# A change to a kernel

A Trainium2 kernel in Tile for eight cores. Each change is traced through the code before it is run; then its result is given, and at the end why.

## The inputs

From the reference program:

~~~python
D_MODEL = 1024
BATCH = 1
SEQ = 256
DEPTH = 2
HEAD_DIM = 64
N_MIX_HEADS = 12
SWA_KV_HEADS = 3
SWA_WINDOW = 128
DIL_GROUPS = ((128, 1), (512, 4), (2048, 16))
DIL_HEADS = 4
MAX_DIL = 16
N_MEM = 256
MEM_HEADS = 4
BLOCK = 128
N_BUCKETS = 32
MAX_DISTANCE = 2048
D_FF = 3584
N_EXPERTS = 8
TOP_K = 2
EPS = 1e-5
NEG = -1e30
SWA_IN = N_MIX_HEADS * HEAD_DIM + 2 * SWA_KV_HEADS * HEAD_DIM + MEM_HEADS * HEAD_DIM
DIL_IN = len(DIL_GROUPS) * 3 * DIL_HEADS * HEAD_DIM + MEM_HEADS * HEAD_DIM
SWA_CAT = N_MIX_HEADS * HEAD_DIM + MEM_HEADS * HEAD_DIM
DIL_CAT = DIL_HEADS * HEAD_DIM + MEM_HEADS * HEAD_DIM
kernel_name = "hybrid_swa_sink_dilated_moe_trunk"
_drawn_inputs = setup_float32
def setup_float32(seed: int = 0) -> dict:
    key = jax.random.key(0)
    ks = iter(jax.random.split(key, 32))
    f32 = jnp.float32
    n_even, n_odd = (DEPTH + 1) // 2, DEPTH // 2
    def nrm(shape, scale):
        return jax.random.normal(next(ks), shape, f32) * scale
    def gain(shape):
        return 1.0 + nrm(shape, 0.02)
    d = D_MODEL
    return {
        "x": nrm((BATCH, SEQ, d), 1.0),
        "mem": nrm((BATCH, N_MEM, d), 1.0),
        "rel_bias_table": nrm((N_BUCKETS, N_MIX_HEADS), 0.2),
        "mem_norm": gain((d,)),
        "norm_mix": gain((DEPTH, d)),
        "norm_ffn": gain((DEPTH, d)),
        "final_norm": gain((d,)),
        "swa_w_in": nrm((n_even, d, SWA_IN), d ** -0.5),
        "swa_sinks": nrm((n_even, N_MIX_HEADS), 0.5),
        "swa_w_mem_kv": nrm((n_even, d, 2 * MEM_HEADS * HEAD_DIM), d ** -0.5),
        "swa_w_out": nrm((n_even, SWA_CAT, d), SWA_CAT ** -0.5),
        "dil_w_in": nrm((n_odd, d, DIL_IN), d ** -0.5),
        "dil_w_mem_kv": nrm((n_odd, d, 2 * MEM_HEADS * HEAD_DIM), d ** -0.5),
        "dil_w_out": nrm((n_odd, DIL_CAT, d), DIL_CAT ** -0.5),
        "ffn_gate": nrm((n_even, d, D_FF), d ** -0.5),
        "ffn_up": nrm((n_even, d, D_FF), d ** -0.5),
        "ffn_down": nrm((n_even, D_FF, d), D_FF ** -0.5),
        "router": nrm((n_odd, d, N_EXPERTS), d ** -0.5),
        "moe_gate": nrm((n_odd, N_EXPERTS, d, D_FF), d ** -0.5),
        "moe_up": nrm((n_odd, N_EXPERTS, d, D_FF), d ** -0.5),
        "moe_down": nrm((n_odd, N_EXPERTS, D_FF, d), D_FF ** -0.5),
    }
def setup_float32(seed=0):
    import zlib
    import numpy as np
    out = dict(_drawn_inputs(seed))
    spreads = {}
    factors = {'mem_norm': 6.672,
     'norm_mix': 5.164,
     'final_norm': 7.513,
     'swa_sinks': 6.37,
     'norm_ffn': 3.579}
    for name, (base, spread) in spreads.items():
        noise = np.random.default_rng([zlib.crc32(name.encode()), seed]).standard_normal(out[name].shape)
        drawn = base * np.exp(spread * noise) if base else spread * noise
        out[name] = __import__('jax').numpy.asarray(drawn.astype(out[name].dtype))
    for name, factor in factors.items():
        out[name] = (out[name] * factor).astype(out[name].dtype)
    return out
def setup_inputs():
    return {k: jnp.asarray(v).astype(jnp.bfloat16) for k, v in setup_float32(0).items()}
~~~

## The kernel

This version passes the check below. Parts that the changes do not touch are left out, as marked.

~~~python
import math
import numpy as np
import concourse.bass as bass
import concourse.tile as tile
from concourse import mybir
BF = mybir.dt.bfloat16
H = mybir.dt.float16
F32 = mybir.dt.float32
I32 = mybir.dt.int32
ACT = mybir.ActivationFunctionType
ALU = mybir.AluOpType
AX = mybir.AxisListType
NEG = -1e30
EPS = 1e-5
D = 1024
S = 256
FF = 3584
C8 = ("core_a", "core_b", "hbm")
def input_shard_spec():
    return {
        "swa_w_out": (None, None, C8),
        "dil_w_out": (None, None, C8),
        "ffn_gate": (None, None, C8),
        "ffn_up": (None, None, C8),
        "ffn_down": (None, C8, None),
        "moe_gate": (None, C8, None, None),
        "moe_up": (None, C8, None, None),
        "moe_down": (None, C8, None, None),
    }
def t5_bucket_np(d):
    d = np.maximum(np.asarray(d), 0)
    ratio = np.maximum(d, 1).astype(np.float32) / np.float32(16)
    large = 16 + (np.log(ratio) / np.float32(math.log(2048 / 16)) * np.float32(16)).astype(np.int32)
    return np.where(d < 16, d, np.minimum(large, 31))
# ... lines 35 to 51 left out
def kernel(tc: tile.TileContext, ins: dict, outs: list) -> None:
    import ml_dtypes
    nc = tc.nc
    G = [list(range(8))]
    bf16 = ml_dtypes.bfloat16
    A = {k: v for k, v in ins.items()}
# ... lines 58 to 79 left out
    with ExitStack() as es:
        pers = es.enter_context(tc.sbuf_pool(name="pers", bufs=1))
        wk = es.enter_context(tc.sbuf_pool(name="wk", bufs=1))
# ... lines 83 to 86 left out
        def T(pool, shape, dt=BF, name=None, **k):
            return pool.tile(shape, dt, name=name, **k)
        def kload(dst, src, eng=None):
            (eng or nc.sync).dma_start(out=dst, in_=src)
        def sload(dst, src):
            for i in range(2):
                kload(dst[:, 4 * i : 4 * i + 4], src[:, 4 * i : 4 * i + 4])
        es.enter_context(tc.manual_schedule())
        xm = T(big, [128, 4, D], name="xm", tag="S0")
        def tload(i, src):
            for t in range(2):
                kload(xm[:, i + t], src.rearrange("(t p) d -> p t d", p=128)[:, t])
# ... lines 99 to 110 left out
        identf_t = T(pers, [128, 128], F32, name="identf")
        identh_t = T(pers, [128, 128], H, name="identh")
        iota_t = T(pers, [128, 256], H, name="iota")
        identf, identh, iota = identf_t[:], identh_t[:], iota_t[:]
        def fill(n):
            ps = pp.tile([128, 256], F32, name="fill", tag="pp")
            for _ in range(n):
                nc.tensor.matmul(ps[:], zero[:, 0:128], zero[:, 0:256], start=True, stop=True, skip_group_check=True)
        scr = T(pers, [128, 2], F32, name="scr")
        nc.vector.tensor_copy(scr[:, 0:1], zero[:, bass.ds(dv_b * 128, 1)])
        wps = pp.tile([128, 256], F32, name="fill", tag="pp")
# ... lines 122 to 180 left out
        MG, MU, MD = [], [], []
        tags = ["S%d" % i for i in (10, 11, 12, 13, 14, 15, 16, 17, 0, 1, 2, 3, 4, 5, 6, 7, 8, 9, 10, 11, 12)]
        def load_chunk(n):
            if n < 14:
                lst, src, nm, i = (MG, mg, "MG", n // 2) if n % 2 == 0 else (MU, mu, "MU", n // 2)
                t_ = T(big, [128, 8, 512], name="%s%d" % (nm, i), tag=tags[n])
                for k in range(8):
                    kload(t_[:, k], src[:, k, i * 512 : i * 512 + 512])
            else:
                i = n - 14
                lst = MD
                t_ = T(big, [128, 16, 256], name="MD%d" % i, tag=tags[n])
                for b in range(0, 16, 2):
                    q, k = divmod(16 * i + b, 28)
                    w = 1 if (i, b) == (6, 14) else 2
                    for c in range(0, 2, w):
                        kload(t_[:, b + c : b + c + w], md[:, k + c : k + c + w, q * 256 : q * 256 + 256])
            lst.append(t_)
# ... lines 199 to 214 left out
        evA = evZ[:, :, 0:128].bitcast(H)
        evB = evZ[:, :, 0:128].bitcast(BF)
        evP = T(wk, [128, 8, 128], F32, name="evP")
        evO = evP[:].bitcast(H)
        evS = [T(wk, [128, 8, 2], F32, name="evS%d" % i) for i in range(2)]
        evS4 = T(wk, [128, 8, 6], F32, name="evS4")
# ... lines 221 to 224 left out
        cc = es.enter_context(tc.collective(replica_groups=G, shared_outs=[t[:] for t in shared], sems=14))
        semi = iter(cc.sems)
        def bcast(dst, src, pat, rearr=False):
            s = next(semi)
            kw = {"rearrange": pat} if rearr else {"repeat": pat}
            inc = cc.remote_dma_broadcast_einops(dst, src, remote_sem=s, **kw)
            return lambda: cc.wait_inc(s, inc, acquire=[dst])
# ... lines 232 to 243 left out
        gps_ = pp.tile([128, 16], F32, name="gps0", tag="pp")
# ... lines 245 to 248 left out
        nc.vector.tensor_copy(identf, ident)
        nc.vector.tensor_copy(identh, ident)
        ssrc = A["swa_sinks"].rearrange("o (g f) -> o g f", f=4)[:, :, bass.ds(gq_p, 1)].rearrange("o g f -> o (g f)")
        kload(sinkb[:, 0:3], ssrc.to_broadcast([128, 3]), nc.gpsimd)
        nc.gpsimd.memset(Wkm[:, :, 0, :], 0.0)
        nc.gpsimd.memset(biasT[:, :, 3, :], 0.0)
        nc.gpsimd.memset(Wkm[:, :, 2, :], 0.0)
        def act_table(func):
            nc.scalar.activation(junk[:], zero[:, 0:1], func)
        junk = T(pers, [128, 1], F32, name="junk")
        act_table(ACT.Exp)
        def prep_evac(hh, src, gcol, ks):
            for k in ks:
                ps = pp.tile([128, 256], BF, name="tp", tag="pp")
                for t in range(2):
                    nc.tensor.transpose(ps[:, t * 128 : t * 128 + 128], src[:, t, k * 128 : k * 128 + 128], ident)
                nc.scalar.activation(hh[:, 0, k, :], ps[:], ACT.Copy, scale=gcol[:, k : k + 1])
                nc.vector.scalar_tensor_tensor(hh[:, 1, k, :], ps[:], gcol[:, k : k + 1], hh[:, 0, k, :], ALU.mult, ALU.subtract)
        sqt = T(early, [128, D], name="sq", tag="sq")
        def square(src, t, ss):
            nc.scalar.activation(sqt[:], src[:, t, :], ACT.Square, scale=1.0 / 32, accum_out=ss[:, t : t + 1])
        def rstd(ss_ap, nm, eps=True):
            rcol = T(pers, [128, 2], F32, name=nm + "rc")
            if eps:
                nc.vector.tensor_scalar(rcol[:], ss_ap, EPS, None, ALU.add)
            nc.gpsimd.tensor_tensor(rcol[:], rcol[:] if eps else ss_ap, mhalf[:], ALU.pow)
            return rcol
        def rowb(rcol, nm):
            ps = pp.tile([128, 2, 128], F32, name="rb", tag="pp")
            for t in range(2):
                nc.tensor.matmul(ps[:, t, :], rcol[:, t : t + 1].to_broadcast([128, 128]), identf, start=True, stop=True, skip_group_check=True)
            Rb = T(pers, [128, 256], F32, name=nm + "Rb", tag="Rb", bufs=2)
            nc.vector.tensor_copy(Rb[:], ps[:].rearrange("p t q -> p (t q)"))
            return Rb
        def clear(ps, n):
            nc.tensor.matmul(ps, ident, zero[:, 0:n], start=True, stop=False, skip_group_check=True)
        def proj_banks(two):
            o = {}
            for nm, w in (("k", 256), ("q", 128), ("v", 192)):
                if not two and nm != "v":
                    o[nm] = [pp.tile([128, w], F32, name="%sps%d" % (nm, j), tag="pp")[:] for j in range(2)]
                    continue
                o[nm] = pp.tile([128, 2, w], F32, name=nm + "ps", tag="pp")
                if two and nm != "v":
                    clear(o[nm][:].rearrange("p j c -> p (j c)"), 2 * w)
            return o
        def row(o, j):
            return o[j] if isinstance(o, list) else o[:, j]
# ... lines 297 to 309 left out
        def evac_k(l, o, Rb):
            for j in range(2):
                n = 128 if j == 0 else 64
                nc.vector.tensor_tensor(kT[l][0:n, j, :], row(o["k"], j)[0:n], Rb[0:n, :], ALU.mult)
        def evac_q(l, o, Rb):
            for j in range(2):
                for h in range(2):
                    r = slice(64 * h, 64 * h + 64)
                    nc.vector.scalar_tensor_tensor(qT[l][r, 2 * j + h, :], row(o["q"], j)[r], 0.125, Rb[r, bass.ds(dv_b * 128, 128)], ALU.mult, ALU.mult)
        def evac_v(l, o, rcol):
            for t in range(2):
                src = o["v"][:, t].rearrange("p (g e) -> p g e", g=3)
                if l:
                    nc.scalar.activation(Vp[l][:, t, 0:3, 0:64], src, ACT.Copy, scale=rcol[:, t : t + 1])
                    continue
                src = src.rearrange("p g (e h) -> p h g e", h=2)
                for h in range(2):
                    nc.scalar.activation(Vp0[h][:, t, 0:480].rearrange("p (g c) -> p g c", g=3)[:, :, 0:32], src[:, h], ACT.Copy, scale=rcol[:, t : t + 1])
        class Mixer:
            def __init__(self, l):
                self.l = l
                self.S = [pp.tile([128, 2, 256], F32, name="S%d" % j, tag="pp") for j in range(2)]
                self.mx, self.ng, self.den, self.sk = (T(early, [128, 4], F32, name="%s%d" % (n, l)) for n in ("mx", "ng", "den", "sk"))
                self.P = T(early, [128, 4, 256], H, name="P%d" % l, tag="P")
                self.dgs = T(early, [128, 4, 128], H, name="dgs%d" % l, tag="dgs")
                self.PT = T(early, [128, 4, 2, 128], H, name="PT%d" % l, tag="PT")
                self.oT = T(early, [128, 2 - l, 128], H, name="oT%d" % l, tag="oT")
            def scores(self, j):
                l = self.l
                nc.tensor.matmul(self.S[j][:].rearrange("p h k -> p (h k)"), flip, biasT[:, l, 2 * j : 2 * j + 2, :].rearrange("p h k -> p (h k)"), start=True, stop=False, skip_group_check=True)
                for h in range(2):
                    nc.tensor.matmul(self.S[j][:, h, :], qT[l][:, 2 * j + h, :], kT[l][:, j, :], start=False, stop=True, skip_group_check=True)
            def maxes(self, j):
                c = slice(2 * j, 2 * j + 2)
                nc.vector.tensor_reduce(self.mx[:, c], self.S[j][:], AX.X, ALU.max)
                if self.l == 0:
                    nc.vector.scalar_tensor_tensor(self.ng[:, c], self.mx[:, c], -1.0, nsink[:, c], ALU.mult, ALU.min)
                    nc.vector.tensor_tensor(self.sk[:, c], sinkb[:, c], self.ng[:, c], ALU.add)
            def exps(self, j):
                for u in (2 * j, 2 * j + 1):
                    nc.scalar.activation(self.P[:, u, :], self.S[j][:, u % 2, :], ACT.Exp, bias=self.ng[:, u : u + 1], accum_out=self.den[:, u : u + 1])
                    if self.l == 0 and u % 2 == 0:
                        c = slice(2 * j, 2 * j + 2)
                        nc.scalar.activation(self.sk[:, c], self.sk[:, c], ACT.Exp)
            def norm(self, j):
                c = slice(2 * j, 2 * j + 2)
                nc.vector.tensor_tensor(self.den[:, c], self.den[:, c], self.sk[:, c], ALU.add)
                nc.vector.reciprocal(self.den[:, c], self.den[:, c])
                for u in (2 * j, 2 * j + 1):
                    nc.vector.tensor_scalar(self.dgs[:, u], identh, self.den[:, u : u + 1], None, ALU.mult)
            def transp(self, u):
                ps = pp.tile([128, 2, 128], F32, name="ptp", tag="pp")
                for t in range(2):
                    nc.tensor.matmul(ps[:, t, :], self.P[:, u, t * 128 : t * 128 + 128], self.dgs[:, u if self.l == 0 or u == 3 else 0], start=True, stop=True, skip_group_check=True)
                if u % 2 == 0:
                    nc.vector.tensor_copy(self.PT[:, u], ps[:])
                else:
                    nc.scalar.copy(self.PT[:, u], ps[:])
            def av0(self, ps, units):
                for h in range(2):
                    for u in units:
                        for t in range(2):
                            nc.tensor.matmul(ps[h][:], Vp0[h][:, t, u * 128 : u * 128 + 128], self.PT[:, u, t, :], start=(u == 0 and t == 0), stop=(u == 3 and t == 1), skip_group_check=True)
            def av(self, j, units):
                l = 1
                ps = pp.tile([128, 128], F32, name="ops", tag="pp")
                mm = [(u, t) for u in units for t in range(2)]
                for i, (u, t) in enumerate(mm):
                    st = u * 128 if u < 3 else u * 128 - 64
                    nc.tensor.matmul(ps[:], Vp[l][:, t].rearrange("p u e -> p (u e)")[:, st : st + 128], self.PT[:, u, t, :], start=(i == 0), stop=(i == len(mm) - 1))
                nc.vector.tensor_copy(self.oT[:, j, :], ps[:])
# ... lines 381 to 392 left out
        bps = pp.tile([6, 512], F32, name="bps", tag="pp")
# ... lines 394 to 397 left out
        def bias_load(l):
            for g in range(3):
                b = brow[3 * l + g : 3 * l + g + 1, 128:384]
                src = bass.AP(tensor=b.tensor, offset=b.offset, ap=[list(b.ap[0]), [1, 128], [1, 256]])
                kload(biasT[:, l, g, :], src, nc.gpsimd)
# ... lines 403 to 421 left out
        oh8 = T(pers, [128, 8], F32, name="oh8")
        kload(oh8[:], e8_d[bass.ds(gq, 1), :].to_broadcast([128, 8]), nc.gpsimd)
        rowf = T(early, [1, 128], name="rowf")
        fsrc = A["final_norm"].rearrange("(q s e) -> s q e", q=4, s=8)[bass.ds(gq, 1)]
        kload(rowf[:].rearrange("p (q e) -> p q e", q=4), fsrc, nc.gpsimd)
        def mem_k(ps, l, parts, last):
            for i in parts:
                for k in range(8):
                    nc.tensor.matmul(ps[:], Wkm[:, k, 2 * l : 2 * l + 2, :].rearrange("p g e -> p (g e)"), mT[:, i, k, :], start=(k == 0 and i == 0), stop=(k == 7 and i == last))
# ... lines 431 to 435 left out
        km = pp.tile([128, 256], F32, name="kmps", tag="pp")
# ... lines 437 to 439 left out
        def mem_v(t):
            ps = pp.tile([128, 128], F32, name="vmps", tag="pp")
            for k in range(8):
                nc.tensor.matmul(ps[:], mT[:, 0, k, t * 128 : t * 128 + 128], Wvm[:, k].rearrange("p l e -> p (l e)"), start=(k == 0), stop=(k == 7))
            src = ps[:, 0:64].rearrange("p (e h) -> p h e", h=2)
            for h in range(2):
                nc.scalar.activation(Vp0[h][:, t, 480:512], src[:, h], ACT.Copy, scale=rm[:, t : t + 1])
            vps.append(ps)
# ... lines 448 to 460 left out
        ops = [pp.tile([128, 128], F32, name="ops", tag="pp") for _ in range(2)]
# ... lines 462 to 464 left out
        nc.scalar.copy(m0.oT[:, 1], ops[1][:])
        w_o0 = bcast(evO, m0.oT[:].rearrange("p j q -> p (j q)"), "R p c -> S p R c")
        act_table(ACT.Silu)
        for t in range(2):
            nc.scalar.activation(vm[:, t, 1, :], vps[t][:, 64:128], ACT.Copy, scale=rm[:, t : t + 1])
        km = pp.tile([128, 256], F32, name="kmps", tag="pp")
        mem_k(km, 1, (0,), 0)
        nc.vector.tensor_tensor(kT[1][64:128, 1, :], km[64:128, :], Rm[64:128, :], ALU.mult)
        hres = pres.tile([128, 256], F32, name="hres")
# ... lines 474 to 477 left out
        gps_ = pp.tile([128, 139], F32, name="gps1", tag="pp")
# ... lines 479 to 482 left out
        nc.vector.tensor_copy(gcols[:], gps_[:, 0:11])
        gfin = T(pers, [128, 128], name="gfin")
        nc.vector.tensor_copy(gfin[:], gps_[:, 11:139])
        rtf = T(pers, [128, 8], F32, name="rtf")
        nc.gpsimd.tensor_copy(rtf[:], rt[:])
# ... lines 488 to 495 left out
        fill(8)
        ev = evO.rearrange("p (q b) (j s) -> p j q b s", b=2, j=2)
        w_o0()
        for j in range(2):
            for q in range(4):
                nc.tensor.matmul(hres[:].rearrange("p (b s) -> p b s", b=2), Wo0[:, q, j, :], ev[:, j, q], start=False, stop=(j == 1 and q == 3), skip_group_check=True)
        def send_h(gcol, evs, nm):
# ... lines 503 to 506 left out
            ps = pp.tile([128, 2], F32, name="ssp", tag="pp")
# ... lines 508 to 510 left out
            nc.vector.tensor_scalar(st[:], ps[:], EPS / 8, None, ALU.add)
            w_s = bcast(evs[:], st[:], "R p c -> S p R c")
            w_h = bcast(evA, hg[:], "R p c -> S p R c")
            fill(14)
            def stats():
                w_s()
                ss = T(pers, [128, 2], F32, name=nm + "ss")
                nc.vector.tensor_reduce(ss[:], evs[:].rearrange("p r c -> p c r"), AX.X, ALU.add)
                return rstd(ss[:], nm, eps=False)
# ... lines 520 to 524 left out
        def gate_up(j):
            n = 2 if j < 3 else 1
            pss = [pp.tile([128, 256], F32, name="gu_f", tag="pp") for _ in range(n)]
            for w, ps in enumerate(pss):
                for k in range(8):
                    W = Wgu[k // 4][:, k % 4]
                    lhs = W[:, w * 512 + j * 128 : w * 512 + j * 128 + 128] if j < 3 else W[:, 384:512]
                    nc.tensor.matmul(ps[:], lhs, evA[:, k, :], start=(k == 0), stop=(k == 7))
            return (pss[0], pss[1], 128, 0) if j < 3 else (pss[0], pss[0], 64, 64)
        def swiglu(j, gp, up, n, o):
            gs = T(wk, [128, 256], F32, name="gs", tag="gs", bufs=2)
            nc.vector.tensor_tensor(gs[0:n], gp[0:n], R1[0:n, :], ALU.mult)
            sg = T(wk, [128, 256], F32, name="sg", tag="sg", bufs=2)
            nc.scalar.activation(sg[0:n], gs[0:n], ACT.Silu)
            us = T(wk, [128, 256], F32, name="us", tag="us", bufs=2)
            nc.vector.tensor_tensor(us[0:n], up[o : o + n], sg[0:n], ALU.mult)
            (nc.gpsimd if j != 2 else nc.vector).tensor_tensor(acts[0:n, j], us[0:n], R1[0:n, :], ALU.mult)
        for j in (3, 0, 1, 2):
            swiglu(j, *gate_up(j))
        act_table(ACT.Exp)
        yf = T(wk, [128, 8, 256], H, name="yf", tag="yf")
        dps = [pp.tile([128, 2, 256], F32, name="dps", tag="pp") for _ in range(4)]
        for j in (3, 0, 1):
            n = 64 if j == 3 else 128
            for r in range(8):
                nc.tensor.matmul(dps[r // 2][:, r % 2, :], Wd[0:n, j, r * 128 : r * 128 + 128], acts[0:n, j], start=(j == 3 and r % 2 == 0), stop=False, skip_group_check=True)
        for r in range(8):
            nc.tensor.matmul(dps[r // 2][:, r % 2, :], Wd[:, 2, r * 128 : r * 128 + 128], acts[:, 2], start=False, stop=True, skip_group_check=True)
            if r % 2:
                if r % 4 == 1:
                    nc.vector.tensor_copy(yf[:, r - 1 : r + 1], dps[r // 2][:])
                else:
                    nc.scalar.copy(yf[:, r - 1 : r + 1], dps[r // 2][:])
        w_y = bcast(evO, yf[:], "R p S c -> S p R c", rearr=True)
        for n in range(13, 16):
            load_chunk(n)
        fill(20)
        w_y()
        for r in range(8):
            nc.tensor.matmul(hres[:], identh, evO[:, r], start=False, stop=(r == 7), skip_group_check=True)
        w_h, stats = send_h(gff[:, 2:3], evS[1], "d")
        r2 = stats()
        R2 = rowb(r2, "d")
        w_h()
        o1 = proj_banks(False)
        proj(o1, "k", evA, Wk1)
        evac_k(1, o1, R2)
        proj(o1, "q", evA, Wq1)
        evac_q(1, o1, R2)
        m1 = Mixer(1)
        for j in range(2):
            m1.scores(j)
            m1.maxes(j)
        proj(o1, "v", evA, Wv1)
        m3 = T(early, [128, 1], F32, name="m3")
        nc.vector.tensor_reduce(m3[:], m1.mx[:, 0:3], AX.X, ALU.max)
        nc.vector.tensor_scalar(m1.ng[:, 0:3], m3[:].to_broadcast([128, 3]), -1.0, None, ALU.mult)
        nc.vector.tensor_scalar(m1.ng[:, 3:4], m1.mx[:, 3:4], -1.0, None, ALU.mult)
        nc.scalar.activation(m1.P[:, 0:2].rearrange("p u k -> p (u k)"), m1.S[0][:].rearrange("p u k -> p (u k)"), ACT.Exp, bias=m1.ng[:, 0:1], accum_out=m1.den[:, 0:1])
        for u in (2, 3):
            nc.scalar.activation(m1.P[:, u], m1.S[1][:, u - 2], ACT.Exp, bias=m1.ng[:, u : u + 1], accum_out=m1.den[:, u : u + 1])
        evac_v(1, o1, r2)
        fill(6)
        nc.vector.tensor_tensor(m3[:], m1.den[:, 0:1], m1.den[:, 2:3], ALU.add)
        nc.vector.reciprocal(m3[:], m3[:])
        nc.vector.tensor_scalar(m1.dgs[:, 0], identh, m3[:], None, ALU.mult)
        nc.vector.reciprocal(m1.den[:, 3:4], m1.den[:, 3:4])
        nc.vector.tensor_scalar(m1.dgs[:, 3], identh, m1.den[:, 3:4], None, ALU.mult)
        for u in range(4):
            m1.transp(u)
        m1.av(0, range(4))
        act_table(ACT.Silu)
        ev1 = evO[:, :, 0:128]
        w_o1 = bcast(ev1, m1.oT[:, 0, :], "R p c -> S p R c")
        gus = [pp.tile([128, 2, 256], F32, name="gu%d" % i, tag="pp") for i in range(3)]
        sgs = [T(early, [128, 256], F32, name="sgm%d" % i, tag=("kT1", "qT1", "kmT0")[i]) for i in range(3)]
        for i in range(3):
            nc.tensor.matmul(gus[i][:].rearrange("p w n -> p (w n)"), ident, zero[:], start=True, stop=True, skip_group_check=True)
            nc.gpsimd.memset(sgs[i][:], 0.0)
        ys = [T(early, [128, 2, 512], name="ys%d" % i) for i in range(2)]
        nc.gpsimd.memset(ys[1][:], 0.0)
        fill(16)
        w_o1()
        ev = ev1.rearrange("p (q b) s -> p q b s", b=2)
        for q in range(4):
            nc.tensor.matmul(hres[:].rearrange("p (b s) -> p b s", b=2), Wo1[:, q, :], ev[:, q], start=False, stop=(q == 3), skip_group_check=True)
        hsb = T(wk, [128, 256], F32, name="hsb", tag="us", bufs=2)
        nc.vector.tensor_copy(hsb[:], hres[:])
        hgf = T(wk, [128, 256], F32, name="hgf", tag="gs", bufs=2)
        nc.vector.tensor_scalar(hgf[:], hsb[:], gff[:, 1:2], None, ALU.mult)
        sq = T(wk, [128, 256], name="hsq", tag="hsq")
        nc.scalar.activation(sq[:], hsb[:], ACT.Square, scale=1.0 / 32)
        hg = T(wk, [128, 256], H, name="hg", tag="hg", bufs=2)
        nc.vector.tensor_copy(hg[:], hsb[:])
        ps = pp.tile([128, 2, 9], F32, name="ssp", tag="pp")
        for t in range(2):
            c = slice(t * 128, t * 128 + 128)
            nc.tensor.matmul(ps[:, t, 1:9], hgf[:, c], rtf[:], start=True, stop=True, skip_group_check=True)
        for t in range(2):
            c = slice(t * 128, t * 128 + 128)
            nc.tensor.matmul(ps[:, t, 0:1], sq[:, c], ones[:, 0:1], start=True, stop=True, skip_group_check=True)
        st = T(wk, [128, 18], F32, name="st3")
        nc.vector.tensor_tensor(st[:], ps[:].rearrange("p t c -> p (t c)"), epst[:].rearrange("p t c -> p (t c)"), ALU.add)
        w_s3 = bcast(evS3[:], st[:], "R p c -> S p R c")
        hgt = T(wk, [128, 256], H, name="hgt")
        tp = pp.tile([128, 256], H, name="tp3", tag="pp")
        for t in range(2):
            nc.tensor.transpose(tp[:, t * 128 : t * 128 + 128], hg[:, t * 128 : t * 128 + 128], identh)
        nc.scalar.copy(hgt[:], tp[:])
        w_h3 = bcast(evA, hgt[:], "R p c -> S p R c")
        for n in range(16, 18):
            load_chunk(n)
        am = [T(early, [128, 4, 256], name="am%d" % i, tag=tg) for i, tg in enumerate(("P", "PT", "Vp", "sq", "kT0", "qT0", "acts"))]
        fill(20)
        w_s3()
        st3 = T(pers, [128, 2, 9], F32, name="st3s")
        nc.vector.tensor_reduce(st3[:].rearrange("p t c -> p (t c)"), evS3[:].rearrange("p r c -> p c r"), AX.X, ALU.add)
        r3 = rstd(st3[:, :, 0], "r3", eps=False)
        L0 = st3[:, :, 1:9]
        m8 = T(wk, [128, 2, 8], F32, name="m8")
        o8 = oh8[:].rearrange("p (o e) -> p o e", o=1).to_broadcast([128, 2, 8])
        so = T(wk, [128, 2, 8], F32, name="so")
        nc.vector.tensor_tensor(so[:], L0, o8, ALU.mult)
        Lo = T(wk, [128, 2], F32, name="Lo")
        nc.vector.tensor_reduce(Lo[:], so[:], AX.X, ALU.add)
        for t in range(2):
            nc.vector.max(m8[:, t], L0[:, t])
        mb = T(pers, [128, 2], name="mb")
        nc.vector.tensor_tensor(mb[:], Lo[:], m8[:, :, 1], ALU.is_ge)
        dif = T(wk, [128, 2], F32, name="dif")
        di2 = T(wk, [128, 2], F32, name="di2")
        gown = T(pers, [128, 2], F32, name="gown")
        nc.gpsimd.tensor_tensor(dif[:], Lo[:], m8[:, :, 0], ALU.subtract)
        nc.gpsimd.tensor_tensor(di2[:], Lo[:], m8[:, :, 1], ALU.subtract)
        nc.gpsimd.tensor_tensor(dif[:], dif[:], di2[:], ALU.add)
        nc.gpsimd.tensor_tensor(dif[:], dif[:], r3[:], ALU.mult)
        nc.scalar.activation(gown[:], dif[:], ACT.Tanh, scale=0.5)
        nc.gpsimd.tensor_scalar(gown[:], gown[:], 0.5, 0.5, ALU.mult, ALU.add)
        nc.gpsimd.tensor_tensor(gown[:], gown[:], mb[:], ALU.mult)
        mr = T(pers, [128, 2], F32, name="mr")
        nc.vector.tensor_tensor(mr[:], mb[:], r3[:], ALU.mult)
        cps = pp.tile([128, 4], F32, name="cps", tag="pp")
        nc.tensor.matmul(cps[:, 2:3], ones, mb[:, 0:1], start=True, stop=False, skip_group_check=True)
        nc.tensor.matmul(cps[:, 2:3], ones, mb[:, 1:2], start=False, stop=True, skip_group_check=True)
        nc.tensor.matmul(cps[:, 0:1], utri, mb[:, 0:1], start=True, stop=True, skip_group_check=True)
        nc.tensor.matmul(cps[:, 1:2], utri, mb[:, 1:2], start=True, stop=False, skip_group_check=True)
        nc.tensor.matmul(cps[:, 1:2], ones, mb[:, 0:1], start=False, stop=True, skip_group_check=True)
        cnt = T(pers, [128, 3], I32, name="cnt")
        nc.vector.tensor_scalar(cnt[:, 0:1], cps[:, 2:3], 1.0, None, ALU.max)
        pos = T(pers, [128, 2], F32, name="pos")
        nc.vector.tensor_copy(pos[:], cps[:, 0:2])
        Sel = T(wk, [128, 2, 256], name="Sel", tag="gs", bufs=2)
        for t in range(2):
            nc.vector.tensor_scalar(Sel[:, t], iota, pos[:, t : t + 1], mr[:, t : t + 1], ALU.is_equal, ALU.mult)
        big1 = T(pers, [128, 1], F32, name="big1")
        nc.vector.tensor_scalar(big1[:], cps[:, 2:3], 128.0, 255.0, ALU.is_gt, ALU.mult)
        nc.vector.tensor_scalar(cnt[:, 1:2], big1[:], 1.0, None, ALU.add)
        why = "a count of at most 256 tokens, made on this core"
        E = mybir.EngineType
        engs = {"pe": (nc.tensor, E.PE), "act": (nc.scalar, E.Activation), "dve": (nc.vector, E.DVE)}
        shp = {nm: [eng.shape_register(i) for i in range(3 if nm == "pe" else 2)] for nm, (eng, _) in engs.items()}
        def load_count(nm, i):
            eng, e = engs[nm]
            v = nc.values_load(cnt[0:1, i : i + 1], engines=(e,), min_val=1, max_val=256, skip_runtime_bounds_check_because=why)
            eng.move_shape([shp[nm][i]], [((1, v),)])
        def dyn(ap, nm, i=0):
            return ap.shape_from_register(shp[nm][i])
        for nm in engs:
            load_count(nm, 0)
        w_h3()
        xg = T(early, [128, 8, 256], name="xg", tag="xg")
        for r in range(0, 8, 2):
            ps = pp.tile([128, 2, 256], F32, name="gps", tag="pp")
            for q in range(2):
                for t in range(2):
                    nc.tensor.matmul(dyn(ps[:, q, :], "pe"), evA[:, r + q, t * 128 : t * 128 + 128], dyn(Sel[:, t], "pe"), start=(t == 0), stop=(t == 1), skip_group_check=True)
            for q in range(2):
                if r % 4:
                    nc.vector.tensor_scalar(dyn(xg[:, r + q], "dve"), dyn(ps[:, q], "dve"), gm8f[:, r + q : r + q + 1], None, ALU.mult)
                else:
                    nc.scalar.activation(dyn(xg[:, r + q], "act"), dyn(ps[:, q], "act"), ACT.Copy, scale=gm8f[:, r + q : r + q + 1])
        for nm in engs:
            load_count(nm, 1)
        hown = T(wk, [128, 2, 128], H, name="hown")
        hv = evA.rearrange("p (q h) (t s e) -> p q h t s e", h=2, t=2, s=4)
        for t in range(2):
            src = hv[:, :, bass.ds(gq_h, 1), t, bass.ds(gq_l, 1), :].rearrange("p q h s e -> p q (h s e)")
            nc.gpsimd.tensor_copy(hown[:, t].rearrange("p (q e) -> p q e", q=4), src)
        SelG = T(wk, [128, 2, 256], H, name="SelG", tag="sg", bufs=2)
        SelGT = T(wk, [128, 2, 256], H, name="SelGT", tag="us", bufs=2)
        for t in range(2):
            nc.vector.tensor_scalar(SelG[:, t], iota, pos[:, t : t + 1], gown[:, t : t + 1], ALU.is_equal, ALU.mult)
        big2 = T(pers, [128, 1], F32, name="big2")
        nc.vector.tensor_scalar(big2[:], cnt[:, 0:1], -2.0, 192.0, ALU.mult, ALU.add)
        nc.vector.tensor_scalar(cnt[:, 2:3], big2[:], 1.0, None, ALU.max)
        def scatter_matrix():
            tp = pp.tile([128, 2, 256], H, name="sgt", tag="pp")
            for b in range(2):
                for t in range(2):
                    nc.tensor.transpose(tp[:, b, t * 128 : t * 128 + 128], SelG[:, t, b * 128 : b * 128 + 128], identh)
            nc.vector.tensor_copy(SelGT[:], tp[:])
        for f in range(28):
            i, c = f // 4, slice(f % 4 * 128, f % 4 * 128 + 128)
            gu = gus[f % 3]
            for w, W in enumerate((MG, MU)):
                for k in range(8):
                    nc.tensor.matmul(dyn(gu[:, w, :], "pe"), W[i][:, k, c], dyn(xg[:, k, :], "pe"), start=(k == 0), stop=(k == 7))
            sg = sgs[f % 3]
            nc.scalar.activation(dyn(sg[:], "act"), dyn(gu[:, 0, :], "act"), ACT.Silu)
            nc.vector.tensor_tensor(am[i][:, f % 4, :], gu[:, 1, :], sg[:], ALU.mult)
            if f == 3:
                scatter_matrix()
                load_chunk(18)
                load_chunk(19)
            if f == 7:
                load_chunk(20)
        y = T(wk, [128, 8, 2, 4, 32], H, name="y", tag="yf")
        nc.gpsimd.memset(y[:, :, :, 3, :], 0.0)
        yl = T(wk, [128, 8, 2, 32], H, name="yl", tag="sg", bufs=2)
        zst = T(wk, [128, 6], F32, name="zst")
        nc.gpsimd.memset(zst[:, 4:6], EPS / 8)
        act_table(ACT.Sqrt)
        z = T(wk, [128, 2, 128], name="z", tag="hgt")
        nc.gpsimd.memset(z[:, :, 96:128], 0.0)
        zl = T(wk, [128, 2, 32], name="zl")
        yTs = T(early, [128, 8, 256], name="yTs", tag="xg")
        yTp, ybp = {}, {}
        FT = 17
        def down(q, f):
            if f == 0:
                for d in range(2):
                    yTp[q, d] = pp.tile([128, 256], F32, name="yT", tag="pp")
                    nc.tensor.matmul(yTp[q, d][:], ident, zero[:, 0:256], start=True, stop=False, skip_group_check=True)
            n = q * 28 + f
            for d in range(2):
                nc.tensor.matmul(dyn(yTp[q, d][:], "pe"), MD[n // 16][:, n % 16, d * 128 : d * 128 + 128], dyn(am[f // 4][:, f % 4, :], "pe"), start=False, stop=(f == (27 if q < 3 else FT - 1)), skip_group_check=True)
            if q == 3:
                nc.tensor.matmul(dyn(hres[:], "pe", 2), ident, dyn(zero[:, 0:256], "pe", 2), start=True, stop=True, skip_group_check=True)
        def slots1(q):
            nc.scalar.copy(yTs[:, 2 * q], yTp[q, 0][:])
            nc.vector.tensor_copy(yTs[:, 2 * q + 1], yTp[q, 1][:])
        def slots2(q):
            yb = pp.tile([128, 2, 256], BF, name="yb", tag="pp")
            for b in range(2):
                ybp[q, b] = yb[:, b]
                for d in range(2):
                    nc.tensor.transpose(yb[:, b, d * 128 : d * 128 + 128], yTs[:, 2 * q + d, b * 128 : b * 128 + 128], ident)
            c = slice(q % 2 * 256, q % 2 * 256 + 256)
            nc.vector.tensor_copy(ys[0][:, q // 2, c], ybp[q, 0])
            nc.scalar.activation(dyn(ys[1][:, q // 2, c], "act", 1), dyn(ybp[q, 1], "act", 1), ACT.Copy)
        def tokens(q):
            c = slice(q % 2 * 256, q % 2 * 256 + 256)
            if q < 3:
                pt = pp.tile([128, 2, 256], F32, name="yp", tag="pp")
                pts = [pt[:, t] for t in range(2)]
            else:
                pts = [pp.tile([128, 256], F32, name="yp", tag="pp")[:] for t in range(2)]
            for t, ps in enumerate(pts):
                nc.tensor.matmul(ps, SelGT[:, 0, t * 128 : t * 128 + 128], ys[0][:, q // 2, c], start=True, stop=False, skip_group_check=True)
                nc.tensor.matmul(dyn(ps, "pe", 1), SelGT[:, 1, t * 128 : t * 128 + 128], dyn(ys[1][:, q // 2, c], "pe", 1), start=False, stop=True, skip_group_check=True)
            for t, ps in enumerate(pts):
                dst, src = y[:, :, t, q, :] if q < 3 else yl[:, :, t, :], ps.rearrange("p (s e) -> p s e", s=8)
                if t == (q < 3):
                    nc.vector.tensor_copy(dst, src)
                else:
                    nc.scalar.copy(dst, src)
        yb3 = []
        def down3(f):
            if f == FT:
                yb3.extend(pp.tile([128, w], F32, name="yb3", tag="pp") for w in (128, 128, 256))
                nc.tensor.matmul(yb3[2][:], ident, zero[:, 0:256], start=True, stop=False, skip_group_check=True)
            w = MD[(84 + f) // 16][:, (84 + f) % 16, :]
            for h in range(2):
                nc.tensor.matmul(yb3[h][:], am[f // 4][:, f % 4, 0:128], w[:, h * 128 : h * 128 + 128], start=(f == FT), stop=(f == 27), skip_group_check=True)
            nc.tensor.matmul(dyn(yb3[2][:], "pe", 1), am[f // 4][:, f % 4, 128:256], dyn(w, "pe", 1), start=False, stop=(f == 27), skip_group_check=True)
        for q in range(4):
            for f in range(28):
                if q < 3 or f < FT:
                    down(q, f)
                else:
                    if f == FT:
                        slots1(3)
                    down3(f)
                    if f == FT + 3:
                        for h in range(2):
                            nc.tensor.matmul(yb3[h][:], yTs[:, 6 + h, 0:128], ident, start=False, stop=False, skip_group_check=True)
                            nc.tensor.matmul(yb3[2][:, h * 128 : h * 128 + 128], yTs[:, 6 + h, 128:256], ident, start=False, stop=False, skip_group_check=True)
                if q and f == 4:
                    slots2(q - 1)
                if q and f == 12:
                    if q == 1:
                        load_count("pe", 2)
                    tokens(q - 1)
                    if q == 3:
                        w_ye = bcast(evO, y[:].rearrange("p s t q e -> p s (t q e)"), "R p S c -> S p R c", rearr=True)
            if q < 3:
                slots1(q)
        nc.vector.tensor_copy(ys[0][:, 1, 256:384], yb3[0][:])
        nc.scalar.copy(ys[0][:, 1, 384:512], yb3[1][:])
        nc.vector.tensor_copy(dyn(ys[1][:, 1, 256:512], "dve", 1), dyn(yb3[2][:], "dve", 1))
        tokens(3)
        w_yl = bcast(evYL[:], yl[:].rearrange("p s t e -> p s (t e)"), "R p S c -> S p R c", rearr=True)
        fpe = pp.tile([128, 2, 96], F32, name="fpe", tag="pp")
        fpl = [pp.tile([128, 32], F32, name="fpl%d" % t, tag="pp") for t in range(2)]
        nc.tensor.matmul(fpe[:], identh, hown[:, :, 0:96], start=True, stop=False, skip_group_check=True)
        for t in range(2):
            nc.tensor.matmul(fpl[t][:], identh, hown[:, t, 96:128], start=True, stop=False, skip_group_check=True)
        sqz = T(wk, [128, 128], F32, name="sqz", tag="hsq")
        w_ye()
        evE = evO.rearrange("p r (t c) -> p r t c", t=2)
        for r in range(8):
            nc.tensor.matmul(fpe[:], identh, evE[:, r, :, 0:96], start=False, stop=(r == 7), skip_group_check=True)
        nc.vector.tensor_tensor(z[:, :, 0:96], fpe[:], gfin[:, 0:96].rearrange("p (o c) -> p o c", o=1).to_broadcast([128, 2, 96]), ALU.mult)
        w_z = bcast(evB, z[:].rearrange("p t c -> p (t c)"), "R p c -> S p R c")
        for t in range(2):
            nc.scalar.activation(sqz[:, 0:96], fpe[:, t], ACT.Square, scale=1.0 / 32, accum_out=zst[:, t : t + 1])
        fill(5)
        w_yl()
        for t in range(2):
            for r in range(8):
                nc.tensor.matmul(fpl[t][:], identh, evYL[:, r, t * 32 : t * 32 + 32], start=False, stop=(r == 7), skip_group_check=True)
        for t in range(2):
            nc.scalar.activation(sqz[:, 0:32], fpl[t][:], ACT.Square, scale=1.0 / 32, accum_out=zst[:, 2 + t : 3 + t])
        for t in range(2):
            nc.vector.tensor_tensor(zl[:, t], fpl[t][:], gfin[:, 96:128], ALU.mult)
        w_zs = bcast(evS4[:], zst[:], "R p c -> S p R c")
        w_zl = bcast(evZL[:], zl[:].rearrange("p t c -> p (t c)"), "R p c -> S p R c")
        w_zs()
        rz = T(pers, [128, 2], F32, name="rz")
        nc.vector.tensor_reduce(rz[:], evS4[:].rearrange("p r (e t) -> p t r e", t=2), AX.XY, ALU.add)
        nc.scalar.activation(rz[:], rz[:], ACT.Sqrt)
        nc.vector.reciprocal(rz[:], rz[:])
        w_z()
        w_zl()
        os_ = [T(early, [128, D], name="o%d" % t, tag=("P", "PT")[t]) for t in range(2)]
        ov = [o[:].rearrange("p (q r e) -> p q r e", q=4, r=8) for o in os_]
        ez = evB.rearrange("p r (t q e) -> p t q r e", t=2, q=4)
        el = evZL[:].rearrange("p r (t e) -> p t r e", t=2)
        nc.vector.tensor_scalar(ov[0][:, 0:2], ez[:, 0, 0:2], rz[:, 0:1], None, ALU.mult)
        kload(out[0:128, 0:512], os_[0][:, 0:512])
        nc.vector.tensor_scalar(ov[0][:, 2], ez[:, 0, 2], rz[:, 0:1], None, ALU.mult)
        nc.scalar.activation(ov[0][:, 3], el[:, 0], ACT.Copy, scale=rz[:, 0:1])
        kload(out[0:128, 512:1024], os_[0][:, 512:1024])
        nc.vector.tensor_scalar(ov[1][:, 0:2], ez[:, 1, 0:2], rz[:, 1:2], None, ALU.mult)
        nc.scalar.activation(ov[1][:, 2], ez[:, 1, 2], ACT.Copy, scale=rz[:, 1:2])
        nc.gpsimd.tensor_scalar(ov[1][:, 3], el[:, 1], rz[:, 1:2], None, ALU.mult)
        kload(out[128:256, :], os_[1][:])
~~~

## The check

Each version is built for the chip and then run in the instruction-level simulator with its race detector on. The run must end, and the outputs must be finite and agree with the reference within bounds. A version can fail by a data race, a semaphore race, a deadlock, NaN or inf, wrong values, a read of memory that it has not written, or a refusal by the build. The simulator fills memory that was never written with NaN and refuses most reads of bytes that still belong to an earlier tile. Tile gives a tile its slot at its first write; tiles of one tag take their slots in the order in which the code first writes them, while other ready work may be reordered; a deadlock over slots is found when the kernel is built. The race detector takes semaphore waits and drains, with what follows from them, as order. Queue order serves between TensorE's matmuls and transposes, except in the row-tile case below; on another engine it does not order a compute instruction's write after an earlier compute instruction's read, whatever the distance. It also counts as data races, when nothing orders them, two engines on one PSUM bank and 32-partition quadrant, reads included; two matmuls from different row tiles of one tiling mode into one bank and quadrant; and two Pool instructions in which different Q7 cores both read or both write the same 16 partitions, the cores being counted from each operand's start partition. A wait on an engine's compute instruction covers its earlier compute instructions. Most reads of SBUF or PSUM bytes last written under another tensor's name are refused, padding included.

## Change 1, to the kernel above

~~~diff
--- before.py
+++ after.py
@@ -738,14 +738,12 @@
                 load_chunk(19)
             if f == 7:
                 load_chunk(20)
-        y = T(wk, [128, 8, 2, 4, 32], H, name="y", tag="yf")
-        nc.gpsimd.memset(y[:, :, :, 3, :], 0.0)
+        y = T(wk, [128, 8, 2, 3, 32], H, name="y", tag="yf")
         yl = T(wk, [128, 8, 2, 32], H, name="yl", tag="sg", bufs=2)
         zst = T(wk, [128, 6], F32, name="zst")
         nc.gpsimd.memset(zst[:, 4:6], EPS / 8)
         act_table(ACT.Sqrt)
-        z = T(wk, [128, 2, 128], name="z", tag="hgt")
-        nc.gpsimd.memset(z[:, :, 96:128], 0.0)
+        z = T(wk, [128, 2, 96], name="z", tag="hgt")
         zl = T(wk, [128, 2, 32], name="zl")
         yTs = T(early, [128, 8, 256], name="yTs", tag="xg")
         yTp, ybp = {}, {}
@@ -816,7 +814,7 @@
                         load_count("pe", 2)
                     tokens(q - 1)
                     if q == 3:
-                        w_ye = bcast(evO, y[:].rearrange("p s t q e -> p s (t q e)"), "R p S c -> S p R c", rearr=True)
+                        w_ye = bcast(evO[:, :, 0:192], y[:].rearrange("p s t q e -> p s (t q e)"), "R p S c -> S p R c", rearr=True)
             if q < 3:
                 slots1(q)
         nc.vector.tensor_copy(ys[0][:, 1, 256:384], yb3[0][:])
@@ -831,11 +829,11 @@
             nc.tensor.matmul(fpl[t][:], identh, hown[:, t, 96:128], start=True, stop=False, skip_group_check=True)
         sqz = T(wk, [128, 128], F32, name="sqz", tag="hsq")
         w_ye()
-        evE = evO.rearrange("p r (t c) -> p r t c", t=2)
+        evE = evO[:, :, 0:192].rearrange("p r (t c) -> p r t c", t=2)
         for r in range(8):
-            nc.tensor.matmul(fpe[:], identh, evE[:, r, :, 0:96], start=False, stop=(r == 7), skip_group_check=True)
-        nc.vector.tensor_tensor(z[:, :, 0:96], fpe[:], gfin[:, 0:96].rearrange("p (o c) -> p o c", o=1).to_broadcast([128, 2, 96]), ALU.mult)
-        w_z = bcast(evB, z[:].rearrange("p t c -> p (t c)"), "R p c -> S p R c")
+            nc.tensor.matmul(fpe[:], identh, evE[:, r], start=False, stop=(r == 7), skip_group_check=True)
+        nc.vector.tensor_tensor(z[:], fpe[:], gfin[:, 0:96].rearrange("p (o c) -> p o c", o=1).to_broadcast([128, 2, 96]), ALU.mult)
+        w_z = bcast(evB[:, :, 0:192], z[:].rearrange("p t c -> p (t c)"), "R p c -> S p R c")
         for t in range(2):
             nc.scalar.activation(sqz[:, 0:96], fpe[:, t], ACT.Square, scale=1.0 / 32, accum_out=zst[:, t : t + 1])
         fill(5)
@@ -858,7 +856,7 @@
         w_zl()
         os_ = [T(early, [128, D], name="o%d" % t, tag=("P", "PT")[t]) for t in range(2)]
         ov = [o[:].rearrange("p (q r e) -> p q r e", q=4, r=8) for o in os_]
-        ez = evB.rearrange("p r (t q e) -> p t q r e", t=2, q=4)
+        ez = evB[:, :, 0:192].rearrange("p r (t q e) -> p t q r e", t=2, q=3)
         el = evZL[:].rearrange("p r (t e) -> p t r e", t=2)
         nc.vector.tensor_scalar(ov[0][:, 0:2], ez[:, 0, 0:2], rz[:, 0:1], None, ALU.mult)
         kload(out[0:128, 0:512], os_[0][:, 0:512])
~~~

### Trace

**Step 1. The hunks.**
- Hunk 1: `y` (pool `wk`, tag `yf`) goes from [128,8,2,4,32] to [128,8,2,3,32], and the Pool memset of its q=3 block goes. `z` (tag `hgt`) goes from [128,2,128] to [128,2,96], and its Pool memset goes.
- Hunk 2: the `w_ye` broadcast now targets `evO[:, :, 0:192]`.
- Hunk 3: `evE` views 192 columns with t=2, c=96, the `fpe` matmul reads `evE[:, r]`, `z[:]` is written whole, and `w_z` targets `evB[:, :, 0:192]`.
- Hunk 4: `ez` views 192 columns with q=3.

No PSUM tile, semaphore count or tag changes.

**Step 2. Is every byte of the packed `y` written before it is sent?** In `tokens(q)`, `dst` is `y[:, :, t, q, :] if q < 3 else yl[:, :, t, :]`, so index 3 of the shortened axis is never used. The source `ps.rearrange("p (s e) -> p s e", s=8)` is [128,8,32], as is the destination.

The calls come at f == 12: q=1 gives tokens(0), q=2 gives tokens(1), q=3 gives tokens(2). Each writes t=0 by `nc.scalar.copy` and t=1 by `nc.vector.tensor_copy`. The send follows tokens(2), so all 2·3·32 = 192 columns per s are written under the name `y`. This closes.

**Step 3. Do the send and its consumer agree?** `evO = evP[:].bitcast(H)` is [128,8,256], and its slice is [128,8,192]. The source `"p s t q e -> p s (t q e)"` is [128,8,192], with column t·96+q·32+e. `evE` splits that into t and c = q·32+e, so `evE[:, r]` is [128,2,96]. It matches `fpe` and `hown[:, :, 0:96]`, whose columns are also q·32+e. Destination rows with gaps already occur in `ev1 = evO[:, :, 0:128]`. Columns 192 to 255 have no reader after this. Values and shapes agree.

**Step 4. `z` and the output.** `z[:]` is [128,2,96], and the operands `fpe[:]` and the broadcast `gfin` are [128,2,96]. Only `fpe` is in PSUM, so the Vector operands are legal. The send is 192 columns into `evB[:, :, 0:192]`.

In `ez`, column t·96+q·32+e maps to (t,q,r,e). The uses are `ez[:, 0, 0:2]`, `ez[:, 0, 2]`, `ez[:, 1, 0:2]` and `ez[:, 1, 2]`. Index 3 is served by `el`. Each output block gets its value; nothing unwritten is read.

**Step 5. Slots.** `y` shares `yf` with the earlier `yf` tile, whose reader is the `w_y` send. `z` shares `hgt` with `hgt`, whose reader is the `w_h3` send. First writes move from Pool to Scalar/Vector but stay in the same order within each tag. Both tiles shrink. No slot cycle appears: tokens(0) needs only that the `w_y` source read has ended, which does not depend on `y`.

**Step 6. What waits went with the removed memset of `y`?** On Pool the order in the code was: two `nc.gpsimd.tensor_copy(hown[:, t]...)`, reading `hv`, a view of `evA`; then the memset of `y`; then those of `zst` and `z`. The `w_ye` send read the bytes that the memset wrote, so it was ordered behind that Pool instruction. A wait on an engine's compute instruction covers its earlier compute instructions, so the send also stood behind both `hown` copies. Does anything depend on that?

**Step 7. The buffer that `hown` reads.** `evA = evZ[:, :, 0:128].bitcast(H)` and `evB = evZ[:, :, 0:128].bitcast(BF)` are the same bytes. The `w_z` broadcast of a core Y writes `evB` on every core X. So core Y's `z` lands where core X's `hown` copies read. A column check: `hv` splits the 256 columns into t=2, s=4, e=32, and for t=0 reads columns 0 to 127 at a core-dependent s of 32 columns, for t=1 columns 128 to 255. The write covers columns 0 to 191, so every t=0 copy overlaps it on all cores.

**Step 8. Who orders Y's write after X's read?** Y issues `w_z` after its own `w_ye()`, then the `fpe` matmuls and the `z` product. The only word from X in that chain newer than `w_h3` is X's `ye` arrival. `w_yl()` comes later in the code, after `w_z`. So X's `hown` copies must precede X's `ye` send by a semaphore path.

Before the change, the path was hown → memset y (same Pool) → send. After it, the sources of `y` are `tokens` evacuations on Scalar and Vector:
- They read PSUM written by TensorE from `SelGT`, `ys`, `am` and `MD`.
- `SelG` depends on `gown`, made on Pool, but `gown` precedes `hown`, so waiting on it covers only earlier Pool work.
- The `sgs` and `ys[1]` memsets are earlier still.
- `zst` is on Pool after `hown`, but it feeds `w_zs`, which follows `w_z`.
- The first consumer of `hown` is the `fpe` matmul, after the `ye` send, and it orders only X's own later work.
- `yTs` reuses tag `xg`, whose readers are TensorE.

No Pool instruction after `hown` feeds X's `ye` send.

**Step 9. Can another rule save it?** If the send is issued from Pool, it stands behind `hown` in that queue, but issue order is not completion order: the Trainium skill's GPSIMD engine reference says completion gates whatever waits on the instruction's semaphore and does not hold back the next Pool instruction. The check likewise says queue order off TensorE does not order a compute instruction's write after an earlier compute instruction's read, whatever the distance.

A ready signal from the receiver, sent once the local readers of `evB` have finished, would order it. The printed `bcast` shows one semaphore per transfer, `cc.remote_dma_broadcast_einops(dst, src, remote_sem=s, **kw)`, and an acquire on the receiving wait; no such signal is printed. The setup lines beside `cc` are left out, as is whether the builder adds one.

Time separation is large, since `hown` is copied before the expert matmuls, but distance is not order for the detector.

**Step 10. The other reader of `evA` and the other shared buffer.** The `gps` gather matmuls read `evA` on TensorE, and `xg`, `am`, `yTs` and `y` follow from them, so X's `ye` covers them. For `evO`, the last earlier readers are the `hres` matmuls after `w_o1()`; X's `h3` send derives from `hres`, and Y sends `ye` after receiving it. Those hold.

**Step 11. Weighing.** Layout, initialisation, slots and shapes all close. What stays open is the cross-core write of `evB` against the Pool reads of `evA` for `hown`: the removed memset carried the only printed order. That forecasts a data race, present on every core pair. Values would probably still be right. The remaining doubt is an unseen ready signal or completion wait inside the collective.

Verdict before the run: it fails with a data race (chance of passing: 30 in 100).

### Result

The version failed with a data race.

~~~text
concourse.bass_interp.WorkerRaceCondition: Worker process crashed during simulation: 2 (exit code 1), 3 (exit code 1), 4 (exit code 1), 6 (exit code 1), 8 (exit code 1)
Worker 2 raised bass_rust.RaceCondition: Multi-core race on evZ_306: prior op issued by core 1, current op issued by core 0 (detected on core 1)
WRITE(evZ_306) without proper synchronization with prior op READ(evZ_306) which is core 1 Pool instruction #56, but this WRITE is only synchronized with core 1 Pool instructions through #55.
Prior Instruction I-1380 :  PL TensorCopy wait:S[DMAHOSTGEN1_88]>=48 out=[dt.float16@hown_1379_set:[[256, 128], [1, 128]]] in=[dt.float16@evZ_306_set:R[Pool_tmp_4222][[2048, 128], [512, 4], [1, 32]]]  layer=timed_kernel
Current Instruction I-2297 :  PL RemoteDMABroadcastHostgenTriggerAnt wait:S[DVE_88]>=164 out=[dt.bfloat16@evZ_306_set:[[2048, 128], [256, 8], [1, 192]]] in=[dt.bfloat16@z_1932_set:[[192, 128], [1, 192]]] contiguous_bytes=384 remote_sem=112 remote_sem_name=collective_11_88 local_sem_update=SyncUpdate(sync_type='semaphore', id=119, ant_name='DMAHOSTGEN0_88', update_mode='sem-add-imm', update_value=16, update_reg=None) src_stride_d=0 src_stride_i=262144 src_stride_j=0 dst_stride_s=512 dst_stride_i=262144 dst_stride_j=0 dim_i=128 dim_j=1 dst_shared=False cce=0 cce_dtype=0 replica_group_size=8 port [cut]
Prior Instruction Traceback:
File "kernel.py", line 712, in kernel
nc.gpsimd.tensor_copy(hown[:, t].rearrange("p (q e) -> p q e", q=4), src)
Current Instruction Traceback:
File "kernel.py", line 836, in kernel
w_z = bcast(evB[:, :, 0:192], z[:].rearrange("p t c -> p (t c)"), "R p c -> S p R c")
File "kernel.py", line 230, in bcast
inc = cc.remote_dma_broadcast_einops(dst, src, remote_sem=s, **kw)
~~~

## Trying a fix

Step 8 found this: the prior READ is core 1's Pool copy into `hown` (#56, I-1380). Core 0's `w_z` WRITE (I-2297) is synchronized with core 1's Pool only through #55. A Pool write into sent bytes of `y`, dependent on `hown`, restores the order.

~~~diff
--- before.py
+++ after.py
@@ -740,4 +740,5 @@
                 load_chunk(20)
         y = T(wk, [128, 8, 2, 3, 32], H, name="y", tag="yf")
+        nc.gpsimd.tensor_copy(y[:, 0, :, 0, 0:1], hown[:, :, 0:1])
         yl = T(wk, [128, 8, 2, 32], H, name="yl", tag="sg", bufs=2)
         zst = T(wk, [128, 6], F32, name="zst")
~~~

The new copy reads both halves of `hown`. `tokens(0)` overwrites its elements from Scalar and Vector, so both wait for it, and the `w_ye` send follows them. Each peer's `w_z` follows that arrival. The copy takes the `yf` slot where the old memset did, and nothing grows. The remaining risk is another order that the memset of `z` carried; on the sender itself, the `fpe` matmul already waits for `hown`. Chance of passing: 89 in 100.

The patched version passed the check.

The run confirms that a Pool write into sent bytes of `y` between the `hown` copies and the `ye` send restores the order; the patched version was not run on a chip. The patch cures the fault and keeps the packed layout. It gives up some freedom: the first evacuations of `tokens(0)` must wait for Pool. A Pool write to any byte of `y` that those evacuations overwrite, at the same place in the code, would serve as well. The feared second order through `z` did not show.

## Why change 1 failed

The check's rule decides the case: a wait on an engine's compute instruction covers its earlier compute instructions. In the passing kernel `nc.gpsimd.memset(y[:, :, :, 3, :], 0.0)` stood after the copies on Pool, and the send read its bytes. The call `w_ye()` itself holds no engine; the `fpe` matmuls wait for the count because they read the acquired `evO`, and `z` and the peer's write follow them.

On a chip the `hown` copies precede nearly all of the 28-step expert loop and the down projection, which the remote write follows, so only the checker objects.

The trace in hindsight. Steps 6 and 8 decided it and hold: nothing printed but the removed `y` memset carried the `hown` reads into the `ye` send. Step 7 is right that `evA` and `evB` share bytes, but it claims too many overlaps. The patched version passed with a Pool write put back at that place.

Step 11 is false in "present on every core pair". The message's `dst_stride_s=512` gives each sender one row of 256 halves, and `hv[:, :, bass.ds(gq_h, 1)...` reads four of eight rows, so at most four senders hit a receiver. Step 7's "where core X's `hown` copies read" has the same excess.

Step 9 left open the issuing engine and an unseen ready signal. The message shows a `PL` trigger and no order.

To carry over. Before deleting a memset of padding in a tile that is broadcast to peers, list the earlier reads and writes on the same engine that its completion put before the send, and check whether a peer's later write to a receive buffer, under any name for its bytes, relied on that order.
